# A change to a kernel

A Trainium2 kernel in Tile for eight cores. Each change is traced through the code before it is run; then its result is given, and at the end why.

## The inputs

From the reference program:

~~~python
D_MODEL = 2048
BATCH = 1
SEQ = 256
DEPTH = 1
CHUNK = 64
NORM_EPS = 1e-6
RWKV_HEAD_DIM = 64
RWKV_HEADS = D_MODEL // RWKV_HEAD_DIM
RWKV_DECAY_LORA = 96
RWKV_AAA_LORA = 96
RWKV_GATE_LORA = 256
RWKV_GN_EPS = 64e-5
GDN_HEAD_DIM = 128
GDN_HEADS = D_MODEL // GDN_HEAD_DIM
GDN_CONV = 4
D_FF = -(-8 * D_MODEL // (3 * 256)) * 256
RWKV_SPLITS = (D_MODEL, D_MODEL, D_MODEL, RWKV_DECAY_LORA, RWKV_AAA_LORA, RWKV_GATE_LORA)
RWKV_COLS = sum(RWKV_SPLITS)
IN_SPLITS = (RWKV_COLS, 3 * D_MODEL, D_MODEL, GDN_HEADS, GDN_HEADS, D_MODEL, D_MODEL)
IN_COLS = sum(IN_SPLITS)
kernel_name = 'hybrid_rwkv7_gdn_sandwich_block'
_drawn_inputs = setup_float32
def setup_float32(seed: int = 0) -> dict:
    key = jax.random.key(0)
    ks = jax.random.split(key, 26)
    L, D = DEPTH, D_MODEL
    nrm = lambda kk, shape, s: s * jax.random.normal(kk, shape, jnp.float32)
    gain = lambda kk, shape: 1.0 + nrm(kk, shape, 0.05)
    dt = jnp.exp(jax.random.uniform(ks[21], (L, GDN_HEADS), jnp.float32, math.log(1e-3), math.log(1e-1)))
    return {
        'x': nrm(ks[0], (BATCH, SEQ, D), 1.0),
        'norm_mix_pre': gain(ks[1], (L, D)),
        'norm_mix_post': gain(ks[2], (L, D)),
        'norm_ffn_pre': gain(ks[3], (L, D)),
        'norm_ffn_post': gain(ks[4], (L, D)),
        'w_in': nrm(ks[5], (L, D, IN_COLS), D ** -0.5),
        'rwkv_mix': jax.random.uniform(ks[6], (L, RWKV_COLS), jnp.float32),
        'rwkv_w0': jnp.linspace(-5.0, 1.0, D, dtype=jnp.float32)[None, :] + nrm(ks[7], (L, D), 0.1),
        'rwkv_w2': nrm(ks[8], (L, RWKV_DECAY_LORA, D), 0.1 * RWKV_DECAY_LORA ** -0.5),
        'rwkv_a0': nrm(ks[9], (L, D), 0.1),
        'rwkv_a2': nrm(ks[10], (L, RWKV_AAA_LORA, D), 0.1 * RWKV_AAA_LORA ** -0.5),
        'rwkv_g2': nrm(ks[11], (L, RWKV_GATE_LORA, D), RWKV_GATE_LORA ** -0.5),
        'rwkv_k_k': 0.85 + nrm(ks[12], (L, D), 0.05),
        'rwkv_k_a': gain(ks[13], (L, D)),
        'rwkv_r_k': nrm(ks[14], (L, RWKV_HEADS, RWKV_HEAD_DIM), 0.1),
        'rwkv_ln_w': gain(ks[15], (L, D)),
        'rwkv_ln_b': nrm(ks[16], (L, D), 0.02),
        'gdn_conv_w': nrm(ks[17], (L, GDN_CONV, 3 * D), GDN_CONV ** -0.5),
        'gdn_a_log': jnp.log(jax.random.uniform(ks[18], (L, GDN_HEADS), jnp.float32, 1.0, 16.0)),
        'gdn_dt_bias': dt + jnp.log(-jnp.expm1(-dt)),
        'gdn_norm_w': gain(ks[19], (L, GDN_HEAD_DIM)),
        'w_out': nrm(ks[20], (L, D, D), D ** -0.5),
        'ffn_w_gate': nrm(ks[22], (L, D, D_FF), D ** -0.5),
        'ffn_w_up': nrm(ks[23], (L, D, D_FF), D ** -0.5),
        'ffn_w_down': nrm(ks[24], (L, D_FF, D), D_FF ** -0.5),
    }
def setup_float32(seed=0):
    import zlib
    import numpy as np
    out = dict(_drawn_inputs(seed))
    spreads = {}
    factors = {'rwkv_w2': 8.0, 'rwkv_k_k': 4.411, 'rwkv_ln_b': 5.102}
    for name, (base, spread) in spreads.items():
        noise = np.random.default_rng([zlib.crc32(name.encode()), seed]).standard_normal(out[name].shape)
        drawn = base * np.exp(spread * noise) if base else spread * noise
        out[name] = jnp.asarray(drawn.astype(out[name].dtype))
    for name, factor in factors.items():
        out[name] = (out[name] * factor).astype(out[name].dtype)
    return out
def setup_inputs():
    return {k: jnp.asarray(v).astype(jnp.bfloat16) for k, v in setup_float32(0).items()}
~~~

## The kernel

This version passes the check below. Parts that the changes do not touch are left out, as marked.

~~~python
import numpy as np
import ml_dtypes
import concourse.bass as bass
from concourse import mybir
from concourse.kernels.custom_comms import mesh
BF = mybir.dt.bfloat16
F32 = mybir.dt.float32
U16 = mybir.dt.uint16
A = mybir.ActivationFunctionType
M = mybir.AluOpType
AXL = mybir.AxisListType
G8 = [list(range(8))]
AX = ("core_a", "core_b", "hbm")
D = 2048
KC = 16
CDEC = -0.5 * float(np.exp(-0.5))
def input_shard_spec():
    s = {}
    for n in ["rwkv_w0", "rwkv_a0", "rwkv_k_k", "rwkv_k_a", "rwkv_ln_w", "rwkv_ln_b",
              "gdn_a_log", "gdn_dt_bias", "norm_mix_post", "norm_ffn_post"]:
        s[n] = (None, AX)
    s["rwkv_r_k"] = (None, AX, None)
    for n in ["rwkv_w2", "rwkv_a2", "rwkv_g2", "w_out", "ffn_w_gate", "ffn_w_up", "ffn_w_down"]:
        s[n] = (None, None, AX)
    return s
# ... lines 26 to 45 left out
def kernel(tc, ins, outs):
    nc = tc.nc
    V, S, P, T = nc.vector, nc.scalar, nc.gpsimd, nc.tensor
    SP = nc.sync
# ... lines 50 to 53 left out
    with ExitStack() as es:
        cp = es.enter_context(tc.sbuf_pool(name="const", bufs=1))
        wp = es.enter_context(tc.sbuf_pool(name="wts", bufs=1))
        kp = es.enter_context(tc.sbuf_pool(name="keep", bufs=1))
# ... lines 58 to 61 left out
        def proj_ps():
            return pj.tile([128, 512], F32, name="proj", tag="proj")
        def sc_ps(t=None):
            if t is None:
                t = "AB"[sc_ps.n % 2]
                sc_ps.n += 1
            return ps.tile([128, 512], F32, name="sc" + t, tag="sc" + t)
        sc_ps.n = 0
        def tr_ps():
            return pt.tile([128, 1024], BF, name="tr", tag="tr")
        def sm_ps():
            return pm.tile([128, 512], F32, name="sm", tag="sm")
        es_rec = ExitStack()
        cur = [es_rec.enter_context(tc.sbuf_pool(name="rec", bufs=1))]
        def sb(shape, dt, name, tag=None, bufs=None):
            return cur[0].tile(shape, dt, name=name, tag=tag or name, bufs=bufs)
        def fl(ap):
            n = len(ap.shape)
            if n == 3:
                return ap.rearrange("p a b -> p (a b)")
            if n == 4:
                return ap.rearrange("p a b c -> p (a b c)")
            return ap
        def run(*gens):
            gens = list(gens)
            while gens:
                for g in list(gens):
                    try:
                        next(g)
                    except StopIteration:
                        gens.remove(g)
        st_ = {}
        BG = []
        def pump(n=1):
            for _ in range(n):
                for g in list(BG):
                    if next(g, StopIteration) is StopIteration:
                        BG.remove(g)
        def chain(*gens):
            for g in gens:
                yield from g
# ... lines 103 to 105 left out
        mk = cp.tile([128, len(names), 128], BF, name="mk")
        idt = cp.tile([128, 128], BF, name="idt")
        ident = idt[:]
        x_tm = sb([128, 2, 2048], BF, "x_tm", tag="xm")
        rowsA = cp.tile([16, 128], BF, name="rowsA")
        neghalf = cp.tile([128, 16], F32, name="neghalf")
        epst = cp.tile([128, 1], F32, name="epst")
        ones1 = cp.tile([128, 1], BF, name="ones1")
        mf = cp.tile([128, 2, 128], F32, name="mf")
        rowsB = cp.tile([10, 128], BF, name="rowsB")
        rowm = cp.tile([1, 448], BF, name="rowm")
        mix3 = cp.tile([3, 256], BF, name="mix3")
        vec = cp.tile([128, 20], F32, name="vec")
        MK = {n: mk[:, i, :] for i, n in enumerate(names)}
        identf, trif = mf[:, 0, :], mf[:, 1, :]
        wlo = wp.tile([128, KC, 60], BF, name="wlo")
        xn = sb([128, KC, 256], BF, "xn")
        xss = sb([128, 2], F32, "xss")
        vecA = cp.tile([128, 16], F32, name="vecA")
        rowsC = cp.tile([21, 128], BF, name="rowsC")
        agb = cp.tile([128, 2, 2], BF, name="agb")
        cvr = cp.tile([4, 3, 256], BF, name="cvr")
# ... lines 128 to 130 left out
        rst = cp.tile([128, 4, 128], BF, name="rst")
        pq = sb([128, 3, 2, 259], BF, "pq")
        w13 = kp.tile([128, 3, 256], BF, name="w13")
        xt0 = kp.tile([128, 2048], BF, name="xt0")
        xo = kp.tile([128, 2, 256], BF, name="xo")
        RZ = [sb([128, 5, 4, 128], BF, "RZ%d" % g) for g in range(2)]
        def wtile(name):
            wtile.n += 1
            return wp.tile([128, KC, 256], BF, name=name, tag="w%d" % ((wtile.n - 1) % 7))
        wtile.n = 0
        def wload(name, c0, w=None):
            if w is None:
                w = wtile(name)
            SP.dma_start(out=w[:], in_=w_in[:, :, bass.ds(pid_s * 256 + c0, 256)])
            return w
        def rsq(src, n, scale, eps, name, dt=F32):
            t = sb([128, n], F32, name + "_t")
            V.tensor_scalar(t[:], src, scale, eps, M.mult, M.add)
            r = sb([128, n], dt, name + "_r")
            P.tensor_tensor(r[:], t[:], neghalf[:, 0:n], M.pow)
            return r
        def rsqA(src, n, scale, eps, name):
            t = sb([128, n], F32, name + "_t")
            S.activation(t[:], src, A.Sqrt, scale=scale, bias=eps)
            r = sb([128, n], F32, name + "_r")
            V.reciprocal(r[:], t[:])
            return r
# ... lines 158 to 160 left out
        with tc.manual_schedule():
# ... lines 162 to 167 left out
            actw = cp.tile([128, 1], F32, name="actw")
# ... lines 169 to 208 left out
            tps = [tr_ps(), pj.tile([128, 1024], BF, name="xtp", tag="proj"), pj.tile([128, 1024], BF, name="xtp", tag="proj"),
                   ps.tile([128, 1024], BF, name="xtp", tag="scA")]
# ... lines 211 to 242 left out
            MM = sb([128, 2, 4, 2, 2, 128], BF, "MM", tag="xm")
            MKT = MM[:, 0]
            MBT = MM[:, 1]
# ... lines 246 to 254 left out
        def proj_g(res, w, c0=0, m0=128, m1=128, c1=128, step=8):
            pp = proj_ps()
            res.append(pp)
            n = 0
            for m, (c, w_) in enumerate(((c0, m0), (c1, m1))):
                for k in range(KC):
                    T.matmul(pp[0:w_, m * 256:(m + 1) * 256], w[:, k, c:c + w_], xn[:, k, :], start=k == 0, stop=k == KC - 1)
                    n += 1
                    if n % step == 0:
                        yield
        def proj(w, c0=0, m0=128, m1=128, c1=128):
            res = []
            for _ in proj_g(res, w, c0, m0, m1, c1):
                pump()
            return res[0]
        def shiftmix(out, src, np_, mc, oc):
            S.activation(out[0:np_, :], src[0:np_, :], A.Identity, scale=oc[0:np_])
            V.scalar_tensor_tensor(out[0:np_, 1:256], src[0:np_, 0:255], mc[0:np_], out[0:np_, 1:256], M.mult, M.add)
        def shiftmix2(dst, src, i0, di):
            for j in range(2):
                S.activation(dst[:, j, :], src[:, j * 256:(j + 1) * 256], A.Identity, scale=omm[:, i0 + di * j:i0 + di * j + 1])
            for j in range(2):
                V.scalar_tensor_tensor(dst[:, j, 1:256], src[:, j * 256:j * 256 + 255], vec[:, i0 + di * j:i0 + di * j + 1], dst[:, j, 1:256], M.mult, M.add)
        def col(i, src=None):
            return (src or vec)[:, i:i + 1]
        es_lo.close()
        hwall = [kp.tile([128, 8, 256], BF, name="hwall%d" % c) for c in range(2)]
        mall = [kp.tile([128, 8, 256], BF, name="mall%d" % c) for c in range(2)]
        ssa = [kp.tile([128, 8, 1], F32, name="ssa%d" % c) for c in range(2)]
        ss2a = [kp.tile([128, 8, 1], F32, name="ss2a%d" % c) for c in range(2)]
# ... lines 285 to 287 left out
        def ag(dst, src, cc=cc, sems=sems_a):
            s_ = sems.pop(0)
            cc.remote_dma_broadcast_einops(dst, src, remote_sem=s_, repeat="R p f -> S p R f")
            cc.wait_inc(s_, 16, acquire=[dst])
        wk = wload("wk", 2048, wk_)
        w2a2 = wp.tile([96, 2, 256], BF, name="w2a2")
        SP.dma_start(out=w2a2[:, 0, :], in_=ins["rwkv_w2"][0])
        SP.dma_start(out=w2a2[:, 1, :], in_=ins["rwkv_a2"][0])
        wr = wload("wr", 0)
        wv = wload("wv", 4096)
        g2 = wp.tile([128, 2, 256], BF, name="g2")
        SP.dma_start(out=g2[:], in_=ins["rwkv_g2"][0].rearrange("(k p) c -> p k c", p=128))
# ... lines 300 to 326 left out
        cvw = cp.tile([128, 24], F32, name="cvw")
        V.tensor_copy(cvw[:], trc[:, 0:24])
        dg = kp.tile([128, 24, 128], BF, name="dg", tag="dgx")
        def gproj(g, w):
            res = []
            yield from proj_g(res, w)
            S.activation(pq[:, g, :, 3:259], res[0][:].rearrange("p (h t) -> p h t", h=2), A.Identity)
            for i in range(g * 8, g * 8 + 8):
                V.tensor_scalar(dg[:, i, :], ident, cvw[:, i:i + 1], None, M.mult)
        def conv(g, nm):
            cps = sc_ps()
            for h in range(2):
                for tap in range(4):
                    T.matmul(cps[:, h * 256:(h + 1) * 256], dg[:, (g * 2 + h) * 4 + tap, :], pq[:, g, h, tap:tap + 256], start=tap == 0, stop=tap == 3)
            t_ = sb([128, 512], BF, "tsil", bufs=2)
            S.activation(t_[:], cps[:], A.Tanh, scale=0.5)
            s2 = sb([128, 2, 256], BF, "s2" + nm)
            V.scalar_tensor_tensor(fl(s2[:]), t_[:], 1.0, cps[:], M.add, M.mult)
            return s2
# ... lines 346 to 360 left out
        omm = cp.tile([128, 20], F32, name="omm")
        V.tensor_scalar(omm[:], vec[:], -1.0, 1.0, M.mult, M.add)
        hv = cp.tile([128, 4], F32, name="hv")
        V.tensor_scalar(hv[:], vec[:, 0:4], 0.5, None, M.mult)
        nvec = cp.tile([128, 10], F32, name="nvec")
        V.tensor_scalar(nvec[:], vec[:, 0:10], -1.0, None, M.mult)
        blkrk = cp.tile([128, 2, 128], BF, name="blkrk")
# ... lines 368 to 422 left out
        QK = sb([128, 4, 128], BF, "QK")
        Xb = sb([128, 4, 128], BF, "Xb")
        Kd = sb([128, 2, 128], BF, "Kd")
        def gdn_scores():
# ... lines 427 to 441 left out
            GB = sc_ps()
# ... lines 443 to 478 left out
            NT = sb([128, 4, 128], BF, "NT")
# ... lines 480 to 489 left out
        def gdn_tok():
# ... lines 491 to 504 left out
            for h in range(2):
                T.transpose(tgv[:, (4 + h) * 128:(5 + h) * 128], kh[:, h, 0:128], ident)
            for q in range(4):
                S.activation(Xb[:, q, :], tgv[:, q * 128:(q + 1) * 128], A.Identity, scale=beh[:, q // 2, q % 2:q % 2 + 1])
# ... lines 509 to 511 left out
        def levels(g):
            tg = "A" if g == 0 else "B"
            gs = slice(g * 4, g * 4 + 4)
            Tc, Yc = T0[:, gs, :], Y0[:, gs, :]
            for li, b in enumerate((2, 4, 8, 16, 32)):
                def half(ap, w):
                    return ap.rearrange("p (n w b) -> p n w b", w=2, b=b)[:, :, w, :]
                def half4(ap, w):
                    return ap.rearrange("p q (n w b) -> p q n w b", w=2, b=b)[:, :, :, w, :]
                def ps4(t):
                    return t[:, 0:256].rearrange("p (q n b) -> p q n b", q=4, b=b)
                R = RZ[g % 2][:, li]
                p1 = sc_ps(tg)
                for q in range(4):
                    T.matmul(p1[:, q * 64:(q + 1) * 64], Nn[:, g * 4 + q, :], half(Yc[:, q, :], 1), start=True, stop=True)
                V.copy_predicated(half4(R, 1), half(MK["u%d" % b], 1).unsqueeze(1).to_broadcast([128, 4, 64 // b, b]).bitcast(U16), ps4(p1))
                yield
                p3 = sc_ps(tg)
                for q in range(4):
                    T.matmul(p3[:, q * 64:(q + 1) * 64], Tc[:, q, :], half(R[:, q, :], 1), start=True, stop=True)
                p2 = sc_ps(tg)
                for q in range(4):
                    T.matmul(p2[:, q * 64:(q + 1) * 64], R[:, q, :], half(Tc[:, q, :], 0), start=True, stop=True)
                S.activation(half4(Yc, 1), ps4(p3), A.Identity)
                if g < 2:
                    S.activation(half4(Tc, 0), ps4(p2), A.Identity)
                else:
                    V.tensor_copy(half4(Tc, 0), ps4(p2))
                if g == 2:
                    P.tensor_copy(R, ident.unsqueeze(1).to_broadcast([128, 4, 128]))
                yield
            p1 = sc_ps(tg)
            for q in range(4):
                T.matmul(p1[0:64, q * 64:(q + 1) * 64], Nn[64:128, g * 4 + q, 0:64], Yc[64:128, q, 64:128], start=True, stop=True)
            R6 = sb([64, 4, 64], BF, "R6%d" % g)
            S.activation(fl(R6[:]), p1[0:64, 0:256], A.Identity)
            yield
            p3 = sc_ps(tg)
            for q in range(4):
                T.matmul(p3[0:64, q * 64:(q + 1) * 64], Tc[0:64, q, 0:64], R6[:, q, :], start=True, stop=True)
            V.tensor_copy(Yc[0:64, :, 64:128], p3[0:64, 0:256].rearrange("p (q t) -> p q t", q=4))
            yield
        run(gdn_scores())
        BG += [levels(2), gdn_tok()]
        pk = proj(wk)
# ... lines 557 to 565 left out
        for j in range(2):
            S.activation(sqk[:, j, :], k_[:, j, :], A.Square, scale=col(KK + j))
        sm1 = sm_ps()
        for tt in range(2):
            for j in range(2):
# ... lines 571 to 577 left out
        vecC = cp.tile([128, 21], F32, name="vecC")
        S.activation(vecC[:], trc[:, 0:21], A.Identity)
        LNW, LNB, GNW = 0, 2, 20
        wff = vecC[:, 4:20]
        rnb = sc_ps()
        for tt in range(2):
            for j in range(2):
                o = (tt * 2 + j) * 2
                T.matmul(rnb[:, (j * 2 + tt) * 128:(j * 2 + tt + 1) * 128], fl(rne[:, o:o + 2, :]), ident,
                         start=True, stop=True)
        kkh = sb([128, 4, 128], BF, "kkh")
        V.tensor_tensor(fl(kkh[:]), fl(kk_[:]), rnb[:], M.mult)
        RA = sb([128, 2, 2, 2, 128], BF, "RA")
# ... lines 591 to 607 left out
        def mask_bc(i, n):
            return mk[:, i, :].unsqueeze(1).to_broadcast([128, n, 128]).bitcast(U16)
        iLE, iGT, iL1, iU1 = (names.index(n_) for n_ in ("le", "gt", "l1", "u1"))
        def hsel(t, c, h2):
            return t[:, c * 4:c * 4 + 4, :].rearrange("p (j h) t -> p h j t", h=2)[:, h2]
        def scores(c, tg):
            for h2 in range(2):
                hp = slice(h2 * 64, h2 * 64 + 64)
                pn = sc_ps(tg)
                for j in range(2):
                    T.matmul(pn[:, j * 128:(j + 1) * 128], RA[hp, j, c, 1, :], Bt_[hp, j, c, :], start=True, stop=True)
                pb = sc_ps(tg)
                for j in range(2):
                    T.matmul(pb[:, j * 256:(j + 1) * 256], Bt_[hp, j, c, :], RA[hp, j, c, :, :].rearrange("p w t -> p (w t)"), start=True, stop=True)
                yield
                pn4 = pn[:, 0:256].rearrange("p (j t) -> p j t", j=2)
                V.copy_predicated(hsel(Nn, c, h2), mask_bc(iGT, 2), pn4)
                V.copy_predicated(hsel(T0, c, h2), mask_bc(iL1, 2), pn4)
                pb4 = pb[:].rearrange("p (j w t) -> p j w t", j=2, w=2)
                V.copy_predicated(hsel(Y0, c, h2), mask_bc(iU1, 2), pb4[:, :, 1, :])
                V.copy_predicated(MBT[:, :, c, 0, :].rearrange("p (j h) t -> p h j t", h=2)[:, h2], mask_bc(iLE, 2), pb4[:, :, 0, :])
        def scores_k(c, tg):
            for h2 in range(2):
                hp = slice(h2 * 64, h2 * 64 + 64)
                pkk = sc_ps(tg)
                for j in range(2):
                    T.matmul(pkk[:, j * 256:(j + 1) * 256], Kt_[hp, j, c, :], RA[hp, j, c, :, :].rearrange("p w t -> p (w t)"), start=True, stop=True)
                yield
                for j in range(2):
                    V.copy_predicated(MKT[:, j * 2 + h2, c, :, :].rearrange("p w t -> p (w t)"), mk[:, iLE:iLE + 2, :].rearrange("p w t -> p (w t)").bitcast(U16),
                                      pkk[:, j * 256:(j + 1) * 256])
        def vside():
# ... lines 640 to 645 left out
            for c in range(2):
                for j in range(2):
                    T.transpose(tv[:, (c * 2 + j) * 128:(c * 2 + j + 1) * 128], v_[:, j, c * 128:(c + 1) * 128], ident)
            Vt = st_["Vt"] = sb([128, 2, 256], BF, "Vt")
            S.activation(fl(Vt[:]), tv[:, 0:512], A.Identity)
            yield
            tk = tr_ps()
            for i, t_ in enumerate((Kt_, Bt_)):
                for j in range(2):
                    T.transpose(tk[:, (i * 2 + j) * 128:(i * 2 + j + 1) * 128], t_[:, j, 0, :], ident)
            KBt = st_["KBt"] = sb([128, 2, 256], BF, "KBt")
            S.activation(fl(KBt[:]), tk[:, 0:512], A.Identity)
# ... lines 658 to 674 left out
        def gate_g(w, nm, dst, c):
            pp = proj_ps()
            for m in range(2):
                for k in range(KC):
                    T.matmul(pp[:, m * 128:(m + 1) * 128], w[:, k, m * 128:(m + 1) * 128], xn[:, k, c * 128:(c + 1) * 128], start=k == 0, stop=k == KC - 1)
                    if k % 8 == 7 and (m, k) != (1, KC - 1):
                        yield
            t_ = sb([128, 2, 128], BF, "tg" + nm, tag="tsil", bufs=2)
            S.activation(fl(t_[:]), pp[:, 0:256], A.Tanh, scale=0.5)
            cs = slice(c * 128, (c + 1) * 128)
            src = pp[:, 0:256].rearrange("p (j t) -> p j t", j=2) if nm == "z" else dst[:, :, cs]
            V.scalar_tensor_tensor(dst[:, :, cs], t_[:], 1.0, src, M.add, M.mult)
            yield
        def gate(w, nm, dst, c):
            run(gate_g(w, nm, dst, c))
        def rw_x(c):
            xp = sc_ps("A")
            for j in range(2):
                if c == 1:
                    T.matmul(xp[:, j * 128:(j + 1) * 128], RA[:, j, 1, 1, :], S0p[:, j, :], start=True, stop=False, skip_group_check=True)
                for h2 in range(2):
                    h = j * 2 + h2
                    T.matmul(xp[:, h * 64:(h + 1) * 64], MKT[:, h, c, 1, :], Vt[:, c, h * 64:(h + 1) * 64], start=c == 0, stop=True, skip_group_check=True)
            Xs = st_["Xs%d" % c] = sb([128, 256], BF, "Xs", bufs=2)
            S.activation(Xs[:], xp[:, 0:256], A.Identity)
            yield
        def rw_out(c):
            Xs = st_["Xs%d" % c]
            tg = "AB"[c]
            up = sc_ps(tg)
            yp = sc_ps(tg)
            for j in range(2):
                if c == 1:
                    T.matmul(yp[:, j * 128:(j + 1) * 128], RA[:, j, 1, 0, :], S0p[:, j, :], start=j == 0, stop=False, skip_group_check=True)
                for h2 in range(2):
                    h = j * 2 + h2
                    hs = slice(h * 64, (h + 1) * 64)
                    T.matmul(yp[:, hs], MKT[:, h, c, 0, :], Vt[:, c, hs], start=c == 0 and h == 0, stop=False, skip_group_check=True)
            for h in range(4):
                T.matmul(up[:, h * 64:(h + 1) * 64], Y0[:, c * 4 + h, :], Xs[:, h * 64:(h + 1) * 64], start=True, stop=True)
            U_ = sb([128, 256], BF, "U_", bufs=2)
            S.activation(U_[:], up[:, 0:256], A.Identity)
            yield
            for h in range(4):
                hs = slice(h * 64, (h + 1) * 64)
                T.matmul(yp[:, hs], MBT[:, h, c, 0, :], U_[:, hs], start=False, stop=True, skip_group_check=True)
            bs = sb([128, 4, 6], F32, "bs", bufs=2)
            st = sb([128, 4, 2], F32, "st", bufs=2)
            for h in range(4):
                V.bn_stats(bs[:, h, :], yp[:, h * 64:(h + 1) * 64])
            for h in range(4):
                V.bn_aggr(st[:, h, :], bs[:, h, :])
            rs = rsq(st[:, :, 1], 4, 1.0, 64e-5, "gn%d" % c)
            yc = sb([128, 4, 64], F32, "yc")
            V.tensor_tensor(yc[:], yp[:, 0:256].rearrange("p (h t) -> p h t", h=4), st[:, :, 0:1].to_broadcast([128, 4, 64]), M.subtract)
            if c == 0:
                sps = sc_ps(tg)
                for j in range(2):
                    js = slice(j * 128, (j + 1) * 128)
                    T.matmul(sps[:, js], KBt[:, 0, js], Vt[:, 0, js], start=True, stop=False)
                    T.matmul(sps[:, js], KBt[:, 1, js], U_[:, js], start=False, stop=True)
                for j in range(2):
                    V.scalar_tensor_tensor(S0p[:, j, :], sps[:, j * 128:(j + 1) * 128], scl[:, j:j + 1], MK["blk"], M.mult, M.mult)
            yield
            yn = sb([128, 4, 64], BF, "yn", bufs=2)
            V.tensor_tensor(yn[:], yc[:], rs[:].unsqueeze(2).to_broadcast([128, 4, 64]), M.mult)
            ty = tr_ps()
            for j in range(2):
                T.transpose(ty[:, j * 128:(j + 1) * 128], fl(yn[:])[:, j * 128:(j + 1) * 128], ident)
            cs = slice(c * 128, (c + 1) * 128)
            if c == 0:
                warm = sm_ps()
                for _ in range(9):
                    T.matmul(warm[:, 0:256], ident, fl(yn[:]), start=True, stop=True)
            V.tensor_tensor(ya[:, :, cs], ty[:, 0:256].rearrange("p (j t) -> p j t", j=2), og[:, :, cs], M.mult)
            V.tensor_tensor(mx[:, c], ya[:, :, cs], yb[:, :, cs], M.add)
            yield
        Sg = sb([128, 2, 128], BF, "Sg")
        mx = kp.tile([128, 2, 2, 128], BF, name="mx")
        hgn = cp.tile([128, 1], F32, name="hgn")
        V.tensor_scalar(hgn[:], vecC[:, GNW:GNW + 1], 0.5, None, M.mult)
        yb = sb([128, 2, 256], BF, "yb")
        def gd_out(c):
            if c == 0:
                Xc = Xb[:, 0:2, :]
            else:
                wps = sc_ps("BA"[c])
                for h in range(2):
                    T.matmul(wps[:, h * 128:(h + 1) * 128], kh[:, h, 128:256], Sg[:, h, :], start=True, stop=True)
                for h in range(2):
                    T.matmul(wps[:, 256 + h * 128:256 + (h + 1) * 128], qh[:, h, 128:256], Sg[:, h, :], start=True, stop=True)
                X1 = sb([128, 2, 128], BF, "X1")
                for h in range(2):
                    V.scalar_tensor_tensor(X1[:, h, :], wps[:, h * 128:(h + 1) * 128], nbeg[:, h:h + 1], Xb[:, 2 + h, :], M.mult, M.add)
                o1b = sb([128, 2, 128], F32, "o1b")
                for h in range(2):
                    S.activation(o1b[:, h, :], wps[:, 256 + h * 128:256 + (h + 1) * 128], A.Identity, scale=egc[:, 2 + h:3 + h])
                Xc = X1[:]
                yield
            up = sc_ps("BA"[c])
            for h in range(2):
                T.matmul(up[:, h * 128:(h + 1) * 128], Y0[:, 8 + c * 2 + h, :], Xc[:, h, :], start=True, stop=True)
            Ug = sb([128, 2, 128], BF, "Ug", bufs=2)
            V.tensor_copy(fl(Ug[:]), up[:, 0:256])
            yield
            if c == 0:
                sgp = sc_ps("BA"[c])
                for h in range(2):
                    T.matmul(sgp[:, h * 128:(h + 1) * 128], Kd[:, h, :], Ug[:, h, :], start=True, stop=True)
                S.activation(fl(Sg[:]), sgp[:, 0:256], A.Identity)
            op = sc_ps("BA"[c])
            for h in range(2):
                T.matmul(op[:, h * 128:(h + 1) * 128], QK[:, c * 2 + h, :], Ug[:, h, :], start=True, stop=True)
            O = sb([128, 2, 128], F32, "O", bufs=2)
            if c == 0:
                V.tensor_copy(fl(O[:]), op[:, 0:256])
            else:
                V.tensor_tensor(fl(O[:]), op[:, 0:256], fl(o1b[:]), M.add)
            oss = sb([128, 2], F32, "oss", bufs=2)
            jk = sb([128, 128], BF, "jk")
            for h in range(2):
                S.activation(jk[:], O[:, h, :], A.Square, accum_out=oss[:, h:h + 1])
            yield
            ro = rsq(oss[:], 2, 1.0 / 128, 1e-6, "ro%d" % c)
            On = sb([128, 2, 128], BF, "On", bufs=2)
            for h in range(2):
                V.tensor_scalar(On[:, h, :], O[:, h, :], ro[:, h:h + 1], None, M.mult)
            to = tr_ps()
            for h in range(2):
                T.transpose(to[:, h * 128:(h + 1) * 128], On[:, h, :], ident)
            cs = slice(c * 128, (c + 1) * 128)
            S.activation(yb[:, :, cs], to[:, 0:256].rearrange("p (h t) -> p h t", h=2), A.Identity, scale=hgn[:])
            yield
        wo = wp.tile([128, KC, 256], BF, name="wo", tag="w2")
        SP.dma_start(out=wo[:], in_=ins["w_out"][0].rearrange("(k p) c -> p k c", p=128))
        SP.dma_start(out=xt0[:], in_=ins["x"][0, 0:128, :])
        fg, fu = (ins[n_][0].rearrange("(k p) c -> p k c", p=128) for n_ in ("ffn_w_gate", "ffn_w_up"))
        def wslot(nm, i):
            return wp.tile([128, KC, 256], BF, name=nm, tag="w%d" % i)
        G0, U0, G1_ = wslot("G0", 3), wslot("U0", 4), wslot("G1", 5)
        SP.dma_start(out=G0[:], in_=fg[:, :, 0:256])
        SP.dma_start(out=U0[:], in_=fu[:, :, 0:256])
        SP.dma_start(out=G1_[:], in_=fg[:, :, 256:512])
        wlast = []
        def wsel(i, m, k):
            U1, W4, W5 = wlast
            if i < 4:
                return ((G0, U0), (G1_, U1))[i // 2][m][:, k, i % 2 * 128:i % 2 * 128 + 128]
            return (W4 if i == 4 else W5)[:, k, m * 128:(m + 1) * 128]
        fd = ins["ffn_w_down"][0].rearrange("(r q) c -> r q c", r=8)
        def fold(c):
            cs = slice(c * 128, (c + 1) * 128)
            bvc = bv[:].rearrange("p (j t) -> p j t", j=2)[:, :, cs]
            V.tensor_tensor(bvc, bvc, og[:, :, cs], M.mult)
            for j in range(2):
                S.activation(og[:, j, cs], og[:, j, cs], A.Identity, scale=col(LNW + j, vecC))
            V.tensor_tensor(yb[:, :, cs], yb[:, :, cs], z2[:, :, cs], M.mult)
            V.tensor_tensor(yb[:, :, cs], yb[:, :, cs], bvc, M.add)
        ywb = kp.tile([128, 256], BF, name="ywb")
        htm = kp.tile([128, 2, 256], F32, name="htm")
        jk2 = kp.tile([128, 256], BF, name="jk2")
        def wout(c):
            yop = proj_ps()
            for k in range(KC):
                T.matmul(yop[:, 0:256], mall[c][:, k // 2, (k % 2) * 128:(k % 2 + 1) * 128], wo[:, k, :], start=k == 0, stop=k == KC - 1)
                if k % 4 == 3 and k < KC - 1:
                    yield
            ssl = kp.tile([128, 1], F32, name="ssl%d" % c)
            S.activation(jk2[:], yop[:, 0:256], A.Square, accum_out=ssl[:])
            ag(ssa[c][:], ssl[:])
            if c == 0:
                V.tensor_tensor(ywb[:], yop[:, 0:256], w13[:, 0, :], M.mult)
                ag(hwall[0][:], ywb[:])
            V.tensor_tensor(htm[:, c, :], yop[:, 0:256], w13[:, 0, :], M.mult)
            yield
        def send_mx(c):
            ag(mall[c][:], fl(mx[:, c]))
        run(scores(0, "A"), *BG)
        BG.clear()
        run(levels(0))
        run(vside(), scores_k(0, "B"))
        Vt, KBt, bv, og = (st_[n] for n in ("Vt", "KBt", "bv", "og"))
        run(rw_x(0))
        gate(wz, "z", z2, 0)
        run(gd_out(0))
        gate(wga, "a", og, 0)
        gate(wgb, "b", z2, 0)
        fold(0)
        run(rw_out(0))
        gate(wz, "z", z2, 1)
        hx0 = kp.tile([128, KC, 128], BF, name="hx0", tag="dgx")
        dra = kp.tile([128, 128], BF, name="dra")
        def total(src, nm, eps):
            t_ = sb([128, 1], F32, nm)
            V.tensor_reduce(t_[:], src[:].rearrange("p r t -> p t r"), AXL.X, M.add)
            if eps is None:
                return rsqA(t_[:], 1, 1.0 / D, epst[:, 0:1], nm + "r")
            return rsq(t_[:], 1, 1.0 / D, eps, nm + "r")
        def bcast(r):
            bp = sm_ps()
            T.matmul(bp[:, 0:128], r[:, 0:1].to_broadcast([128, 128]), identf, start=True, stop=True)
            return bp
        ra = [None, None]
        def h_mm(b):
            hp = sc_ps("A")
            for kk in range(4):
                k = b * 4 + kk
                T.matmul(hp[:, kk * 128:(kk + 1) * 128], xt0[:, k * 128:(k + 1) * 128], ident, start=True, stop=False)
                T.matmul(hp[:, kk * 128:(kk + 1) * 128], hwall[0][:, k // 2, (k % 2) * 128:(k % 2 + 1) * 128], dra[:], start=False, stop=True)
            V.tensor_tensor(hx0[:, b * 4:b * 4 + 4, :], hp[:].rearrange("p (k t) -> p k t", k=4),
                            wff[:, b * 4:b * 4 + 4].unsqueeze(2).to_broadcast([128, 4, 128]), M.mult)
        def resid(c):
            V.scalar_tensor_tensor(htm[:, c, :], htm[:, c, :], ra[c][:, 0:1], xo[:, c, :], M.mult, M.add)
            s2 = sb([128, 1], F32, "s2_%d" % c)
            S.activation(jk2[:], htm[:, c, :], A.Square, accum_out=s2[:, 0:1])
            ag(ss2a[c][:], s2[:])
        def hsend1():
            V.tensor_tensor(hwt[:], htm[:, 1, :], w13[:, 2, :], M.mult)
            th_ = tr_ps()
            for j in range(2):
                T.transpose(th_[:, j * 128:(j + 1) * 128], hwt[:, j * 128:(j + 1) * 128], ident)
            V.tensor_copy(fl(hw1[:]), th_[:, 0:256])
            ag(hwall[1][:], fl(hw1[:]))
        def ffn_h0():
            fp = st_["fp1"] = proj_ps()
            h_mm(0)
            for b in range(4):
                if b < 3:
                    h_mm(b + 1)
                if b == 1:
                    resid(0)
                for k in range(b * 4, b * 4 + 4):
                    for ii in range(2):
                        for m in range(2):
                            T.matmul(fp[:, (ii * 2 + m) * 128:(ii * 2 + m + 1) * 128], (G0, U0)[m][:, k, ii * 128:(ii + 1) * 128], hx0[:, k, :],
                                     start=k == 0 and ii == 0 and m == 0, stop=k == KC - 1, skip_group_check=True)
                yield
        E_ = mybir.EngineType
        with tc.manual_schedule(engines={E_.PE, E_.DVE, E_.Activation, E_.Pool}):
            send_mx(0)
            wlast.append(wslot("U1", 6))
            P.memset(wlast[0][0:1, 0, 0:1], 0.0)
            side = chain(scores(1, "B"), levels(1), rw_out(1))
            side2 = chain(gd_out(1), scores_k(1, "A"), rw_x(1))
            def both(g, *sides, n=None):
                while n is None or n > 0:
                    if next(g, side) is side:
                        return
                    for s_ in sides:
                        next(s_, None)
                    n = n and n - 1
            next(side)
            both(gate_g(wga, "a", og, 1), side)
            both(wout(0), side, side2)
            gb = gate_g(wgb, "b", z2, 1)
            both(gb, side, side2, n=3)
            ra[0] = total(ssa[0], "ra0", 4e-6)
            V.tensor_scalar(dra[:], ident, ra[0][:, 0:1], None, M.mult)
            both(gb, side2)
            for n_, sl in (("W4", 0), ("W5", 1)):
                t_ = wslot(n_, sl)
                wlast.append(t_)
                P.memset(t_[0:1, 0, 0:256:64], 0.0)
            fh = ffn_h0()
            both(fh, side, side2, n=1)
            fold(1)
            both(fh, side, side2)
            run(side2)
            run(side)
            send_mx(1)
        SP.dma_start(out=wlast[0][:], in_=fu[:, :, 256:512])
        SP.dma_start(out=wlast[1][:, :, 0:128], in_=fg[:, :, 512:640])
        SP.dma_start(out=wlast[1][:, :, 128:256], in_=fu[:, :, 512:640])
        SP.dma_start(out=wlast[2][:, :, 0:64], in_=fg[:, :, 640:704])
        SP.dma_start(out=wlast[2][:, :, 64:128], in_=fu[:, :, 640:704])
        fp1 = st_["fp1"]
        es_rec.close()
        cur[0] = es.enter_context(tc.sbuf_pool(name="post", bufs=1, reuse_waits="tile"))
        ss3a = [sb([128, 8, 1], F32, "ss3a%d" % c) for c in range(2)]
        hpc = [sb([128, 8, 4, 128], BF, "hpc%d" % c) for c in range(2)]
        hpd = [sb([128, 8, 2, 128], BF, "hpd%d" % c) for c in range(2)]
        oall = [sb([128, 8, 256], BF, "oall%d" % c) for c in range(2)]
        hw1 = sb([128, 2, 128], BF, "hw1")
        hwt = sb([128, 256], BF, "hwt")
        hid = [sb([128, 6, 128], BF, "hid%d" % c) for c in range(2)]
        rbb = [sb([128, 128], F32, "rbb%d" % c) for c in range(2)]
        wdA = sb([128, 8, 4, 256], BF, "wdA")
        wdB = sb([128, 8, 2, 256], BF, "wdB")
        def norm2(c):
            r2 = total(ss2a[c], "rb%d" % c, 1e-6)
            bp = bcast(r2)
            V.tensor_copy(rbb[c][:], bp[:, 0:128])
        def ffn_mm(c, i0, i1, fp=None, o=0):
            fp = fp or proj_ps()
            for ii, i in enumerate(range(i0, i1), o):
                for m in range(2 if i < 5 else 1):
                    for k in range(KC):
                        T.matmul(fp[:, (ii * 2 + m) * 128:(ii * 2 + m + 1) * 128], wsel(i, m, k),
                                 hx0[:, k, :] if c == 0 else hwall[1][:, k // 2, (k % 2) * 128:(k % 2 + 1) * 128],
                                 start=k == 0, stop=k == KC - 1)
            return fp
        def ffn_act(c, i0, i1, fp):
            gu = sb([128, 2, 2, 128], BF, "gu", bufs=2)
            gth = sb([128, 2, 128], BF, "gth", bufs=2)
            nf = min(i1, 5) - i0
            V.tensor_tensor(gu[:, 0:nf], fp[:, 0:nf * 256].rearrange("p (i m t) -> p i m t", m=2, t=128),
                            rbb[c][:].unsqueeze(1).unsqueeze(1).to_broadcast([128, nf, 2, 128]), M.mult)
            if i1 == 6:
                o = nf * 256
                V.tensor_tensor(gu[0:64, 1, 0, :], fp[0:64, o:o + 128], rbb[c][0:64, :], M.mult)
                V.tensor_tensor(gu[0:64, 1, 1, :], fp[64:128, o:o + 128], rbb[c][64:128, :], M.mult)
            def act(pp_, a, b):
                S.activation(gth[0:pp_, a:b], gu[0:pp_, a:b, 0, :], A.Tanh, scale=0.5)
                V.scalar_tensor_tensor(gth[0:pp_, a:b], gth[0:pp_, a:b], 1.0, gu[0:pp_, a:b, 0, :], M.add, M.mult)
                V.tensor_tensor(hid[c][0:pp_, i0 + a:i0 + b, :], gth[0:pp_, a:b], gu[0:pp_, a:b, 1, :], M.mult)
            act(128, 0, nf)
            if i1 == 6:
                act(64, 1, 2)
        def down_mm(c):
            dp = sc_ps()
            seq = [(r, i) for i in range(5) for r in range(8)] + [(r, 5) for r in range(8)]
            for n_, (r, i) in enumerate(seq):
                np_ = 128 if i < 5 else 64
                hh, wd_, ii = (hpc[c], wdA, i) if i < 4 else (hpd[c], wdB, i - 4)
                T.matmul(dp[:, 0:256], hh[0:np_, r, ii, :], wd_[0:np_, r, ii, :], start=n_ == 0, stop=n_ == len(seq) - 1)
            return dp
        def down_ss(c, dp):
            s3 = sb([128, 1], F32, "s3_%d" % c)
            S.activation(jk2[:], dp[:, 0:256], A.Square, accum_out=s3[:, 0:1])
            ag(ss3a[c][:], s3[:], cc2, sems_b)
        def fin(c, dp):
            r3 = total(ss3a[c], "r3%d" % c, None)
            ot = sb([128, 256], F32, "ot%d" % c)
            oo = sb([128, 256], BF, "oo%d" % c)
            V.scalar_tensor_tensor(ot[:], dp[:, 0:256], r3[:, 0:1], w13[:, 1, :], M.mult, M.mult)
            V.tensor_tensor(oo[:], ot[:], htm[:, c, :], M.add)
            ag(oall[c][:], oo[:], cc2, sems_b)
            SP.dma_start(out=outs[0][0, c * 128:(c + 1) * 128, :].rearrange("p (r c) -> p r c", r=8), in_=oall[c][:])
        def hsend(c, part):
            if part == 0:
                ag(hpc[c][:].rearrange("p r i t -> p r (i t)"), fl(hid[c][:, 0:4, :]), cc2, sems_b)
            else:
                ag(hpd[c][:].rearrange("p r i t -> p r (i t)"), fl(hid[c][:, 4:6, :]), cc2, sems_b)
        with tc.manual_schedule(engines={E_.PE, E_.DVE, E_.Activation, E_.Pool}):
            for c in range(2):
                V.memset(hid[c][64:128, 5, :], 0.0)
            norm2(0)
            fp2 = proj_ps()
            ffn_mm(0, 2, 3, fp2)
            ffn_act(0, 0, 2, fp1)
            run(wout(1))
            ffn_mm(0, 3, 4, fp2, 1)
            ra[1] = total(ssa[1], "ra1", 4e-6)
            resid(1)
            fp3 = proj_ps()
            ffn_mm(0, 4, 5, fp3)
            hsend1()
            P.memset(wdA[0:1, :, 0, 0:1], 0.0)
            P.memset(wdB[0:1, 0, :, 0:1], 0.0)
            ffn_act(0, 2, 4, fp2)
            es_cc.close()
            sh = [t[:] for l in (ss3a, hpc, hpd, oall) for t in l]
            with tc.collective(replica_groups=G8, shared_outs=sh, sems=8) as cc2:
                sems_b = list(cc2.sems)
                for r in range(8):
                    SP.dma_start(out=wdA[:, r, :, :], in_=fd[r, 0:512, :].rearrange("(i p) c -> p i c", p=128))
                SP.dma_start(out=wdB[:, :, 0, :], in_=fd[:, 512:640, :].rearrange("r p c -> p r c"))
                SP.dma_start(out=wdB[0:64, :, 1, :], in_=fd[:, 640:704, :].rearrange("r p c -> p r c"))
                ffn_mm(0, 5, 6, fp3, 1)
                hsend(0, 0)
                fp1 = ffn_mm(1, 0, 2)
                ffn_act(0, 4, 6, fp3)
                hsend(0, 1)
                norm2(1)
                fp2 = ffn_mm(1, 2, 4)
                ffn_act(1, 0, 2, fp1)
                fp3 = ffn_mm(1, 4, 6)
                ffn_act(1, 2, 4, fp2)
                hsend(1, 0)
                d0 = down_mm(0)
                ffn_act(1, 4, 6, fp3)
                hsend(1, 1)
                down_ss(0, d0)
# ... lines 1058 to 1062 left out
~~~

## The check

Each version is built for the chip and then run in the instruction-level simulator with its race detector on. The run must end, and the outputs must be finite and agree with the reference within bounds. A version can fail by a data race, a semaphore race, a deadlock, NaN or inf, wrong values, a read of memory that it has not written, or a refusal by the build. The simulator fills memory that was never written with NaN and refuses most reads of bytes that still belong to an earlier tile. Tile gives a tile its slot at its first write; tiles of one tag take their slots in the order in which the code first writes them, while other ready work may be reordered; a deadlock over slots is found when the kernel is built.

## Change 1, to the kernel above

~~~diff
--- before.py
+++ after.py
@@ -738,14 +738,11 @@
             yield
             yn = sb([128, 4, 64], BF, "yn", bufs=2)
             V.tensor_tensor(yn[:], yc[:], rs[:].unsqueeze(2).to_broadcast([128, 4, 64]), M.mult)
+            yield
             ty = tr_ps()
             for j in range(2):
                 T.transpose(ty[:, j * 128:(j + 1) * 128], fl(yn[:])[:, j * 128:(j + 1) * 128], ident)
             cs = slice(c * 128, (c + 1) * 128)
-            if c == 0:
-                warm = sm_ps()
-                for _ in range(9):
-                    T.matmul(warm[:, 0:256], ident, fl(yn[:]), start=True, stop=True)
             V.tensor_tensor(ya[:, :, cs], ty[:, 0:256].rearrange("p (j t) -> p j t", j=2), og[:, :, cs], M.mult)
             V.tensor_tensor(mx[:, c], ya[:, :, cs], yb[:, :, cs], M.add)
             yield
@@ -796,9 +793,11 @@
                 S.activation(jk[:], O[:, h, :], A.Square, accum_out=oss[:, h:h + 1])
             yield
             ro = rsq(oss[:], 2, 1.0 / 128, 1e-6, "ro%d" % c)
+            yield
             On = sb([128, 2, 128], BF, "On", bufs=2)
             for h in range(2):
                 V.tensor_scalar(On[:, h, :], O[:, h, :], ro[:, h:h + 1], None, M.mult)
+            yield
             to = tr_ps()
             for h in range(2):
                 T.transpose(to[:, h * 128:(h + 1) * 128], On[:, h, :], ident)
@@ -830,6 +829,7 @@
                 S.activation(og[:, j, cs], og[:, j, cs], A.Identity, scale=col(LNW + j, vecC))
             V.tensor_tensor(yb[:, :, cs], yb[:, :, cs], z2[:, :, cs], M.mult)
             V.tensor_tensor(yb[:, :, cs], yb[:, :, cs], bvc, M.add)
+            yield
         ywb = kp.tile([128, 256], BF, name="ywb")
         htm = kp.tile([128, 2, 256], F32, name="htm")
         jk2 = kp.tile([128, 256], BF, name="jk2")
@@ -859,7 +859,7 @@
         run(gd_out(0))
         gate(wga, "a", og, 0)
         gate(wgb, "b", z2, 0)
-        fold(0)
+        run(fold(0))
         run(rw_out(0))
         gate(wz, "z", z2, 1)
         hx0 = kp.tile([128, KC, 128], BF, name="hx0", tag="dgx")
@@ -908,14 +908,29 @@
                         for m in range(2):
                             T.matmul(fp[:, (ii * 2 + m) * 128:(ii * 2 + m + 1) * 128], (G0, U0)[m][:, k, ii * 128:(ii + 1) * 128], hx0[:, k, :],
                                      start=k == 0 and ii == 0 and m == 0, stop=k == KC - 1, skip_group_check=True)
-                yield
+                    if k % 2 == 1:
+                        yield
+        rbb = [kp.tile([128, 128], F32, name="rbb%d" % c) for c in range(2)]
+        def norm2(c):
+            r2 = total(ss2a[c], "rb%d" % c, 1e-6)
+            bp = bcast(r2)
+            V.tensor_copy(rbb[c][:], bp[:, 0:128])
+        def ffn_mm(c, i0, i1, fp, o=0):
+            for ii, i in enumerate(range(i0, i1), o):
+                for m in range(2 if i < 5 else 1):
+                    for k in range(KC):
+                        T.matmul(fp[:, (ii * 2 + m) * 128:(ii * 2 + m + 1) * 128], wsel(i, m, k),
+                                 hx0[:, k, :] if c == 0 else hwall[1][:, k // 2, (k % 2) * 128:(k % 2 + 1) * 128],
+                                 start=k == 0, stop=k == KC - 1)
+                        if k % 8 == 7:
+                            yield
         E_ = mybir.EngineType
         with tc.manual_schedule(engines={E_.PE, E_.DVE, E_.Activation, E_.Pool}):
             send_mx(0)
             wlast.append(wslot("U1", 6))
             P.memset(wlast[0][0:1, 0, 0:1], 0.0)
             side = chain(scores(1, "B"), levels(1), rw_out(1))
-            side2 = chain(gd_out(1), scores_k(1, "A"), rw_x(1))
+            side2 = chain(gd_out(1), scores_k(1, "A"), rw_x(1), fold(1))
             def both(g, *sides, n=None):
                 while n is None or n > 0:
                     if next(g, side) is side:
@@ -925,7 +940,10 @@
                     n = n and n - 1
             next(side)
             both(gate_g(wga, "a", og, 1), side)
-            both(wout(0), side, side2)
+            w0_ = wout(0)
+            both(w0_, n=2)
+            next(side)
+            both(w0_)
             gb = gate_g(wgb, "b", z2, 1)
             both(gb, side, side2, n=3)
             ra[0] = total(ssa[0], "ra0", 4e-6)
@@ -935,18 +953,20 @@
                 t_ = wslot(n_, sl)
                 wlast.append(t_)
                 P.memset(t_[0:1, 0, 0:256:64], 0.0)
-            fh = ffn_h0()
-            both(fh, side, side2, n=1)
-            fold(1)
-            both(fh, side, side2)
+            SP.dma_start(out=wlast[0][:], in_=fu[:, :, 256:512])
+            SP.dma_start(out=wlast[1][:, :, 0:128], in_=fg[:, :, 512:640])
+            SP.dma_start(out=wlast[1][:, :, 128:256], in_=fu[:, :, 512:640])
+            SP.dma_start(out=wlast[2][:, :, 0:64], in_=fg[:, :, 640:704])
+            SP.dma_start(out=wlast[2][:, :, 64:128], in_=fu[:, :, 640:704])
+            both(ffn_h0(), side, side2)
+            fp2 = proj_ps()
+            t2 = ffn_mm(0, 2, 3, fp2)
+            both(t2, side, side2, n=2)
+            norm2(0)
+            both(t2, side, side2)
             run(side2)
             run(side)
             send_mx(1)
-        SP.dma_start(out=wlast[0][:], in_=fu[:, :, 256:512])
-        SP.dma_start(out=wlast[1][:, :, 0:128], in_=fg[:, :, 512:640])
-        SP.dma_start(out=wlast[1][:, :, 128:256], in_=fu[:, :, 512:640])
-        SP.dma_start(out=wlast[2][:, :, 0:64], in_=fg[:, :, 640:704])
-        SP.dma_start(out=wlast[2][:, :, 64:128], in_=fu[:, :, 640:704])
         fp1 = st_["fp1"]
         es_rec.close()
         cur[0] = es.enter_context(tc.sbuf_pool(name="post", bufs=1, reuse_waits="tile"))
@@ -957,22 +977,8 @@
         hw1 = sb([128, 2, 128], BF, "hw1")
         hwt = sb([128, 256], BF, "hwt")
         hid = [sb([128, 6, 128], BF, "hid%d" % c) for c in range(2)]
-        rbb = [sb([128, 128], F32, "rbb%d" % c) for c in range(2)]
         wdA = sb([128, 8, 4, 256], BF, "wdA")
         wdB = sb([128, 8, 2, 256], BF, "wdB")
-        def norm2(c):
-            r2 = total(ss2a[c], "rb%d" % c, 1e-6)
-            bp = bcast(r2)
-            V.tensor_copy(rbb[c][:], bp[:, 0:128])
-        def ffn_mm(c, i0, i1, fp=None, o=0):
-            fp = fp or proj_ps()
-            for ii, i in enumerate(range(i0, i1), o):
-                for m in range(2 if i < 5 else 1):
-                    for k in range(KC):
-                        T.matmul(fp[:, (ii * 2 + m) * 128:(ii * 2 + m + 1) * 128], wsel(i, m, k),
-                                 hx0[:, k, :] if c == 0 else hwall[1][:, k // 2, (k % 2) * 128:(k % 2 + 1) * 128],
-                                 start=k == 0, stop=k == KC - 1)
-            return fp
         def ffn_act(c, i0, i1, fp):
             gu = sb([128, 2, 2, 128], BF, "gu", bufs=2)
             gth = sb([128, 2, 128], BF, "gth", bufs=2)
@@ -1018,16 +1024,13 @@
         with tc.manual_schedule(engines={E_.PE, E_.DVE, E_.Activation, E_.Pool}):
             for c in range(2):
                 V.memset(hid[c][64:128, 5, :], 0.0)
-            norm2(0)
-            fp2 = proj_ps()
-            ffn_mm(0, 2, 3, fp2)
             ffn_act(0, 0, 2, fp1)
             run(wout(1))
-            ffn_mm(0, 3, 4, fp2, 1)
+            run(ffn_mm(0, 3, 4, fp2, 1))
             ra[1] = total(ssa[1], "ra1", 4e-6)
             resid(1)
             fp3 = proj_ps()
-            ffn_mm(0, 4, 5, fp3)
+            run(ffn_mm(0, 4, 5, fp3))
             hsend1()
             P.memset(wdA[0:1, :, 0, 0:1], 0.0)
             P.memset(wdB[0:1, 0, :, 0:1], 0.0)
@@ -1040,15 +1043,18 @@
                     SP.dma_start(out=wdA[:, r, :, :], in_=fd[r, 0:512, :].rearrange("(i p) c -> p i c", p=128))
                 SP.dma_start(out=wdB[:, :, 0, :], in_=fd[:, 512:640, :].rearrange("r p c -> p r c"))
                 SP.dma_start(out=wdB[0:64, :, 1, :], in_=fd[:, 640:704, :].rearrange("r p c -> p r c"))
-                ffn_mm(0, 5, 6, fp3, 1)
+                run(ffn_mm(0, 5, 6, fp3, 1))
                 hsend(0, 0)
-                fp1 = ffn_mm(1, 0, 2)
+                fp1 = proj_ps()
+                run(ffn_mm(1, 0, 2, fp1))
                 ffn_act(0, 4, 6, fp3)
                 hsend(0, 1)
                 norm2(1)
-                fp2 = ffn_mm(1, 2, 4)
+                fp2 = proj_ps()
+                run(ffn_mm(1, 2, 4, fp2))
                 ffn_act(1, 0, 2, fp1)
-                fp3 = ffn_mm(1, 4, 6)
+                fp3 = proj_ps()
+                run(ffn_mm(1, 4, 6, fp3))
                 ffn_act(1, 2, 4, fp2)
                 hsend(1, 0)
                 d0 = down_mm(0)
~~~

### Trace

1. Hunks in the diff's order.
 - `rw_out`: a yield between `yn` and `ty`; the `warm` tile (tag `sm`) and its nine matmuls are removed.
 - `gd_out`: yields after `ro` and after `On`.
 - `fold`: becomes a generator with one yield.
 - `run(fold(0))` replaces `fold(0)`.
 - `ffn_h0`: yields every two k. `rbb` moves to `kp`. `norm2` and `ffn_mm` move up, and `ffn_mm` becomes a generator with a required `fp`.
 - `side2` gains `fold(1)`.
 - `wout(0)` runs with a single `next(side)` in its middle.
 - The five weight DMAs into U1, W4 and W5 move up; `ffn_mm(0,2,3)` and `norm2(0)` move into the first block.
 - The old definitions go, and the second block wraps calls in `run` with explicit `proj_ps()`.

2. The counts decide the trace order, and dependencies follow that order.
 - `side`: `scores` yields 2, `levels` 5*2+2 = 12, `rw_out` now 4. Call 15 emits `up`, `yp` and `U_`; 16 emits `yc`; 17 emits `yn`; 18 emits `ty`, `ya` and `mx`.
 - `side2`: `gd_out(1)` yields 6 (X1/o1b, Ug, oss, ro, On, yb), `scores_k` 2. Call 9 finishes MKT and emits `rw_x`; call 10 emits `fold(1)`.

3. Driving them.
 - `next(side)`: 1. `gate_g` yields at k=7 and 15 for m=0, k=7 for m=1, and once at the end, so 4: side = 5.
 - `both(w0_, n=2)` has no sides, and n goes 2, 1, 0. Then `next(side)` = 6, and `both(w0_)` takes the last two yields of `wout` (k=11 and final).
 - `both(gb, side, side2, n=3)`: side = 9, side2 = 3. `both(gb, side2)`: the fourth trip emits the z2 product, side2 = 4.
 - `ffn_h0` yields 2 per b, 8 in all. Trip 1: side 10, side2 5. Trip 2: 11, 6 (yb). Trip 5: 14, 9 (Xs1). Trip 6: 15, 10 (`fold(1)`). Trip 8: 17, exhausted.
 - `t2` trip 1: side 18.

4. Does `rw_out(1)` find `st_["Xs1"]`? Call 15 falls in trip 6 and `rw_x(1)` in trip 5, so the key and the writes precede it. MKT for c=1 is complete at call 9, before call 15 reads `MKT[:, h, c, 0, :]`.

5. Is `fold(1)` traced after its inputs and before its readers? It reads z2 chunk 1 (written by gb's last trip), og chunk 1 (gate a), and yb chunk 1 (side2 call 6). `V.tensor_tensor(ya[:, :, cs], ty..., og...)` and the `mx` add come at side call 18, after trip 6. The order that was formerly written out explicitly survives through the count, with two side trips to spare.

6. PSUM tag A: could new interleaving hold slots for ever? `gd_out`'s wps, up and op are read before each yield, and the new yields come after `op` is consumed. Only `pkk` lives across a yield. Trip 3 makes the first pkk; trip 4 has no `h_mm`, reads it and makes the second; trip 5 runs `h_mm(3)` with one tile, then reads the second pkk. At most two are live. The pool depths are in lines left out, but `scores` on B already needs pn and pb together, and B has `side` as its only user in this block.

7. Tag proj: `fp1` stays live from `ffn_h0`, and `fp2` now from the first block, both until the second. gb's pp is finished before fp1. Next comes `ffn_act(0, 0, 2, fp1)` ahead of `wout(1)`, so yop takes fp1's slot, and fp3 takes it after `htm` is written. Two slots suffice. The initial transposes make two `xtp` tiles of this tag; the depth line itself is left out. In the tail, fp1 for c=1 follows `ffn_act(0,2,4,fp2)`, fp2 follows `ffn_act(0,4,6,fp3)`, and fp3 follows `ffn_act(1,0,2,fp1)`. No third tile is live.

8. Accumulation in fp2: `start=k == 0` clears the whole bank's bits but not its data, as the Trainium skill's PSUM page states. The m=0 group ends at k=15 before m=1 starts, and `ffn_mm(0,3,4,fp2,1)` starts later still on other columns. The yields at k=7 let other banks be written, not this one. In `ffn_h0` the single start is unchanged and its pieces stay in one bank.

9. Moved DMAs: are U1, W4 and W5 written before `t2` reads? `wlast` has three entries before `wsel` unpacks it. i=2 uses G1_ and then U1 columns 0:128; the U1 load is traced before `ffn_mm`. W4 and W5 slots are claimed by `P.memset(t_[0:1, 0, 0:256:64], 0.0)` after gb and gate a have been traced, and the DMAs overwrite those bytes afterwards. W5 columns 128:256 are never loaded, but i=5 has only m=0, so columns 0:128 are read.

10. Can the SP queue close a cycle? These loads wait for Pool memsets, which wait for the earlier gate matmuls. The U1 half is needed by t2's m=1, traced after `norm2(0)`. Side call 18 was emitted in t2 trip 1, so `mx` does not wait for U1 in PE order. Even a send of mx placed ahead of the U1 load would therefore close no ring.

11. `norm2(0)` in the first block: DVE, Pool and PE wait for `ss2a[0]`. Its sender is `resid(0)` in `ffn_h0` at b=1 (trip 3), traced before on every core, and depending on ra[0], htm and xo alone. The `sems.pop(0)` order stays mall0, ssa0, hwall0, ss2a0, mall1, so every semaphore keeps its use.

12. New names and memory: `rbb` in `kp` is written by `V.tensor_copy(rbb[c][:], bp[:, 0:128])` before `ffn_act` reads it. `total(…,"rb0")` now takes tiles from the `rec` pool, and they are read by `bcast` before `es_rec.close()`. `kp` grows by 2*512 B and `rec` by three [128, 1] tiles, while `post` shrinks. The total cannot be formed from the printed lines. Operands keep their engines: Pool's pow works on SBUF tiles, and bp is read by DVE.

13. Removed warm matmuls: their tile had no reader, so no value depended on it. `sm` is then used by `bcast`, which writes before reading. New yields in c=0 calls under `run` only resume at once. yn, O and On have two buffers, and yc and ro have no competing writer between their yields.

14. Weighing: the riskiest change is the implicit order of `fold(1)` and Xs1 against `rw_out(1)`, closed by `both(ffn_h0(), side, side2)` with call 10 of side2 in trip 6 and call 18 of side in `t2`. Slot and queue orders also close. What remains is unseen space and pool depth. The forecast is a pass.

Verdict before the run: it passes the check (chance of passing: 84 in 100).

### Result

The version passed the check.

## Why change 1 passed

A near version read memory that it had not written, or went out of bounds:

~~~text
concourse.bass_interp.WorkerFailure: Worker process crashed during simulation: 6 (exit code 1)
Worker 6 raised RuntimeError: Attempt to read data for sbuf tensor U1_1438 (id: 174) accessed memory that's potentially conflicting with
- wz_375 (line 139, id: 60)
~~~

From that version to this one:

~~~diff
--- before.py
+++ after.py
@@ -954,4 +954,9 @@
                 wlast.append(t_)
                 P.memset(t_[0:1, 0, 0:256:64], 0.0)
+            SP.dma_start(out=wlast[0][:], in_=fu[:, :, 256:512])
+            SP.dma_start(out=wlast[1][:, :, 0:128], in_=fg[:, :, 512:640])
+            SP.dma_start(out=wlast[1][:, :, 128:256], in_=fu[:, :, 512:640])
+            SP.dma_start(out=wlast[2][:, :, 0:64], in_=fg[:, :, 640:704])
+            SP.dma_start(out=wlast[2][:, :, 64:128], in_=fu[:, :, 640:704])
             both(ffn_h0(), side, side2)
             fp2 = proj_ps()
@@ -963,9 +968,4 @@
             run(side)
             send_mx(1)
-        SP.dma_start(out=wlast[0][:], in_=fu[:, :, 256:512])
-        SP.dma_start(out=wlast[1][:, :, 0:128], in_=fg[:, :, 512:640])
-        SP.dma_start(out=wlast[1][:, :, 128:256], in_=fu[:, :, 512:640])
-        SP.dma_start(out=wlast[2][:, :, 0:64], in_=fg[:, :, 640:704])
-        SP.dma_start(out=wlast[2][:, :, 64:128], in_=fu[:, :, 640:704])
         fp1 = st_["fp1"]
         es_rec.close()
~~~

The easiest break is the new early reader of U1. `t2 = ffn_mm(0, 2, 3, fp2)` uses i=2, and `wsel` returns `((G0, U0), (G1_, U1))[i // 2][m]`, so its m=1 half reads U1 columns 0:128 inside the first manual block. Before the loads, U1 holds only what `P.memset(wlast[0][0:1, 0, 0:1], 0.0)` wrote: one element.

The near version traced the loads after `send_mx(1)`, below that reader. Dependencies follow the order of the code, so nothing made the matmul wait for a later load. The message shows it: the read of `U1_1438` met bytes "potentially conflicting with" `wz_375`, the earlier tile in that memory.

The passing version puts `SP.dma_start(out=wlast[0][:], in_=fu[:, :, 256:512])` ahead of `both(ffn_h0(), side, side2)` and so ahead of `t2`. That load writes the whole tile, and t2's m=1 matmuls must wait for it. W4 and W5 are first read later, through `ffn_mm(0, 4, 5, fp3)` and `ffn_mm(0, 5, 6, fp3, 1)`; the message names U1 alone. The deciding rule, that a reader sees only writes the code puts before it, is Tile's tracing as the message bears it out.

On a chip. No chip run of this version is shown, and a pass in the simulator leaves that open.

The trace in hindsight. The forecast was right. Step 9 decided it: "the U1 load is traced before `ffn_mm`" is exactly what the near version lacked. Step 14 ranked the `fold(1)` and Xs1 order as riskiest; that order recounts correctly, but the near run failed on U1.

Step 9 is false in one clause, "the DMAs overwrite those bytes afterwards". The memset `t_[0:1, 0, 0:256:64]` touches columns 0, 64, 128 and 192; W5's loads cover 0:128, so 128 and 192 keep zeros. They are never read, since i=5 has only m=0.

Slot depths in steps 6 and 7, and space in step 12, rested on lines left out; the pass settles them for the build and simulator.

To carry over. When a matmul is moved earlier, check that the DMA filling each tile it selects is also placed before it in the code; a one-element memset that claims the slot does not supply the data.
